# A change to a kernel

A Trainium2 kernel in raw Bass. Each change is traced through the code before it is run; then its result is given, and at the end why.

## The inputs

From the reference program:

~~~python
D_MODEL = 1024
BATCH = 1
SEQ = 2048
DEPTH = 1
CHUNK = 64
Q_BLOCK = 128
EPS = 1e-6
N_HEADS_A = 8
N_KV_A = 2
HEAD_DIM = 64
ROT_DIM = HEAD_DIM // 4
ROPE_THETA = 500000.0
N_IDX_HEADS = 8
IDX_DIM = 32
IDX_ROT_DIM = IDX_DIM // 4
TOPK_MAX = 256
WIDTH_A = N_HEADS_A * HEAD_DIM
POOL_WINDOWS = (2, 4, 8, 16)
N_POOL_GROUPS = 4
POOL_GROUP_DIM = 128
WIDTH_B = N_POOL_GROUPS * POOL_GROUP_DIM
N_BRANCHES = 2
SPLIT_SIZES = (
    WIDTH_A,
    N_KV_A * HEAD_DIM,
    N_KV_A * HEAD_DIM,
    N_IDX_HEADS * IDX_DIM,
    IDX_DIM,
    N_IDX_HEADS,
    WIDTH_A,
    WIDTH_B,
    WIDTH_B,
    N_BRANCHES * D_MODEL,
)
D_IN = int(sum(SPLIT_SIZES))
SPLIT_POINTS = [int(s) for s in np.cumsum(SPLIT_SIZES)[:-1]]
N_Q_HEADS = 8
N_KV_HEADS = 2
GQ = N_Q_HEADS // N_KV_HEADS
WINDOW = 128
BLOCK = 128
ROPE_THETA_2 = 10000.0
D_A = N_Q_HEADS * HEAD_DIM
D_KV = N_KV_HEADS * HEAD_DIM
CHUNK_2 = 128
N_GROUPS = 4
D_B = D_MODEL // 2
GROUP_W = D_B // N_GROUPS
NEG = -1e30
def setup_inputs(seed=0):
    out = dict(first_inputs(seed))
    for name, value in second_inputs(seed + 1).items():
        if name != "x":
            out[name + "_2"] = value
    return out
def setup_inputs(seed=0):
    import zlib
    import numpy as np
    out = dict(_drawn_inputs(seed))
    spreads = {}
    factors = {'norm_g': 5.422,
     'merge_bias': 8.0,
     'q_norm_g': 8.0,
     'k_norm_g': 8.0,
     'g_post_2': 33.744,
     'sinks_2': 200.0,
     'ln_v_g_2': 64.0,
     'ln_v_b_2': 200.0,
     'b_ada_2': 8.0,
     'g_pre_2': 8.0,
     'b_s_2': 33.89,
     'w_proj_a_2': 6.49}
    for name, (base, spread) in spreads.items():
        noise = np.random.default_rng([zlib.crc32(name.encode()), seed]).standard_normal(out[name].shape)
        drawn = base * np.exp(spread * noise) if base else spread * noise
        out[name] = __import__('jax').numpy.asarray(drawn.astype(out[name].dtype))
    for name, factor in factors.items():
        out[name] = (out[name] * factor).astype(out[name].dtype)
    return out
~~~

## The kernel

This version passes the check below. Parts that the changes do not touch are left out, as marked.

~~~python
from contextlib import ExitStack
import numpy as np
import concourse.bass as bass
from concourse import mybir
ALU = mybir.AluOpType
ACT = mybir.ActivationFunctionType
F32 = mybir.dt.float32
F32R = mybir.dt.float32r
BF16 = mybir.dt.bfloat16
F16 = mybir.dt.float16
I32 = mybir.dt.int32
U32 = mybir.dt.uint32
AX = mybir.AxisListType.X
DS = bass.ds
P = 128
# ... lines 16 to 19 left out
BANK = 512
# ... lines 21 to 36 left out
Q2, K2, V2, ZA2, UB2, VB2, ZB2, GA2 = 0, 512, 640, 768, 1280, 1792, 2304, 2816
# ... lines 38 to 44 left out
    for theta, half in FREQS:
        out.append(np.float32(theta) ** (-np.arange(half, dtype=np.float32) / np.float32(half)))
    return [float(v) for v in np.concatenate(out)]
class Counter:
    def __init__(self, eng, sem, base=0):
        self.eng, self.sem, self.base, self.n = eng, sem, base, 0
    def __call__(self, ins):
        ins.then_inc(self.sem, 1)
        self.n += 1
        self.eng.wait_ge(self.sem, self.base + self.n)
def f32(ap):
    return ap.bitcast(F32)
# ... lines 57 to 63 left out
def constants(c, sb, sem):
# ... lines 65 to 92 left out
    def rows_waited(eng):
        eng.wait_ge(rows_loaded, 16 * 7)
# ... lines 95 to 157 left out
KH = KD // 2
Y11, S1, S2, Y12, S3, S4, Y22 = range(7)
READ = (Y11, Y12, Y22, S1, S2, S3, S4)
NEEDED = (Y11, S1, S2, Y12, S4, S3, Y22)
def apart(i):
    return (i % 2 * (T // 2) + i // 2) * P
def token_blocks(c, stack, tag):
    sb, _, _ = c.alloc(stack, tag)
    low, high = [], []
    for m in range(7):
# ... lines 168 to 173 stand in the diff
        raw = []
        for m in range(7):
            raw.append(sb(f"raw{m}", [P, KH, BANK], F32))
            sb(f"beside{m}", [P, KH, BANK], F32)
        return raw, sb("w_raw", [P, 2, KD, P], F32)
def load_token_block(c, sp, half, b):
    sp.dma_start(c.h_raw[b][:], c.h2[READ.index(b), :, :, half * BANK:(half + 1) * BANK].rearrange("k p t -> p k t")
                 ).then_inc(c.h2_loaded[b], 16)
def load_pair(c, sp, *columns):
    for j, col in enumerate(columns):
        sp.dma_start(c.w2_raw[:, j], c.w_in_2[0, :, col:col + P].rearrange("(k p) n -> p k n", p=P)).then_inc(c.w2_loaded, 16)
OPEN = 4
RING = KD + KD // 2
def merge_raw(c, tag):
    with ExitStack() as shared:
        sb, _, _ = c.alloc(shared, tag)
        return sb("w_raw", [P, KD, D], F32), sb("in_raw", [P, RING, BANK], F32)
NQ = 3
def first_keys(c, stack, tag):
    sb, _, _ = c.alloc(stack, tag)
# ... lines 194 to 204 left out
    sp.dma_start(v[:, 4 * n:4 * n + 4].rearrange("p t g w -> p t (g w)"), c.v1[4 * n:4 * n + 4].rearrange("t p n -> p t n")
                 ).then_inc(c.v_loaded, 16)
def load_merge_weights(c, sp, n, second, landed):
# ... lines 208 to 218 stand in the diff
    def step(u):
        for offset, stage in stages:
            t = u - offset
            if 0 <= t < T:
                stage(t, t % 2, t // 2)
    for u in range(first):
        step(u)
        if u == 1 and weights:
            weights()
        if u == 2 and later:
            later()
    if eng is not None:
        with eng.Fori(0, turns) as i:
# ... lines 232 to 242 left out
def phase_tokens(c, stack, second):
    SCALE, H, PROJECT, HEADS, PACK, TURN = range(6)
    nc = c.nc
    sb, ps, sem = c.alloc(stack, "t2" if second else "t1")
# ... lines 247 to 252 left out
        half = HD // 2
    else:
        pieces = [(0, 0, 3 * THIRD)]
        banks = [(b * THIRD, b * BANK, THIRD) for b in range(3)]
        width = 3 * THIRD
        half = HD // 8
# ... lines 259 to 264 stand in the diff
    w_lo = sb("w_lo", [P, KD, width], F32R)
    x_in = sb("x_in", [P, 2, D], F32)
    xs = sb("xs", [P, 2, D], F32)
# ... lines 268 to 280 left out
    if second:
# ... lines 282 to 289 left out
        h_sums = sb("h_sums", [P, 4, KH, P], F32)
# ... lines 291 to 320 left out
    def done(eng, name, t):
        eng.wait_ge(s[name], t + 1 + SEED)
    def reuse(eng, name, t, depth):
        eng.wait_ge(s[name], t + 1 + SEED - depth)
# ... lines 325 to 328 left out
    def rotate(step, x, tmp, t, lo, n, heads):
# ... lines 330 to 335 left out
        nc.vector.tensor_tensor(a, tmp[:, 0], tmp[:, 1], ALU.subtract)
# ... lines 337 to 341 left out
    with nc.Block() as block:
        @block.sync
        def _(sp):
# ... lines 345 to 372 left out
            def store_h(t, slot, used):
                if second:
# ... lines 375 to 378 left out
                    else:
                        sp.dma_start(c.h2[2, :, :, DS(used * P, P)].rearrange("k p t -> p k t"), h32[:, slot, KH:]
# ... lines 381 to 409 left out
                                 f32(qiT[:, slot]).rearrange("p h t -> p (h t)")).then_inc(out_stored[slot], 16)
            def ahead(turn):
                if turn == H + 1:
# ... lines 413 to 422 stand in the diff
                rows_waited(sp)
            for slot in (0, 1):
                sp.wait_ge(h_stored[slot], 16 * (1 + (second and slot)) * T // 2)
# ... lines 426 to 428 left out
        def _(pool):
# ... lines 430 to 450 left out
            def h_low(t, slot, used):
                done(pool, "hi_done", t)
                nc.gpsimd.tensor_tensor(hT[:, slot, 1], h32[:, slot if second else 0], f32(hT[:, slot, 0]), ALU.subtract
# ... lines 454 to 471 left out
            def pack_low(t, slot, used):
                done(pool, "pack_hi", t)
                for g in range(NKV):
                    last = nc.gpsimd.tensor_tensor(k_pack[:, g, 1], spread(qn[:, slot, NH + g, :], 1, 2), f32(k_pack[:, g, 0]),
                                                   ALU.subtract)
                last.then_inc(s["lo_pool"], 1)
            if second:
                pipeline(pool, [(SCALE, inverse_norm), (H, h_low), (PACK, pack_low), (HEADS, head_norms)], setup_masks)
            else:
                pipeline(pool, [(SCALE, inverse_norm), (HEADS, head_norms), (H, h_low), (PACK, pack_low)], setup_masks)
        @block.scalar
        def _(act):
            def split_weights():
                for k in range(KD):
                    act.wait_ge(w_loaded[k], 16 * len(pieces))
                    nc.scalar.activation(w_hi[:, k, :], w_raw[:, k, :], ACT.Copy).then_inc(w_hi_done, 1)
            def setup_high():
                if second:
                    act.wait_ge(setup_pe, 1)
                    nc.scalar.activation(wsT[:, 0], pk_ps[:, 0:4, :], ACT.Copy).then_inc(setup_pe, 1)
# ... lines 492 to 499 left out
            def h_high(t, slot, used):
# ... lines 501 to 504 left out
                nc.scalar.activation(hT[:, slot, 0], h32[:, slot if second else 0], ACT.Copy).then_inc(s["hi_done"], 1)
            def projected(t, slot, used):
# ... lines 507 to 510 left out
                if second:
                    nc.scalar.activation(pj[:, slot, 0:768], pj_ps[:, 0:768], ACT.Copy)
                    nc.scalar.activation(pj[:, slot, 768:1280], pj_ps[:, 1024:1536], ACT.Gelu
                                         ).then_inc(s["pj_done"], 1)
                else:
                    nc.scalar.activation(pj[:, slot, :].rearrange("p (b w) -> p b w", b=3),
                                         pj_ps[:].rearrange("p (b w) -> p b w", b=3)[:, :, 0:THIRD], ACT.Copy
# ... lines 518 to 530 left out
            def pack_high(t, slot, used):
# ... lines 532 to 536 left out
                nc.scalar.activation(q_pack[:, :, 0, :], qn[:, slot, 0:NH, :], ACT.Copy)
                nc.scalar.activation(k_pack[:, :, 0], spread(qn[:, slot, NH:QK, :], 2, 2), ACT.Copy)
                values = pj[:, slot, V1:V1 + NKV * HD].rearrange("p (g w) -> p g w", g=NKV)
                last = nc.scalar.activation(v[:, slot], values, ACT.Copy)
                if not second:
                    qi = pj[:, slot, QI1:KI1].rearrange("p (h w) -> p h w", h=IH)
                    nc.scalar.activation(qi_pack[:, :, :, 0, :], spread(qi, 2, 2), ACT.Copy)
                    last = nc.scalar.activation(ki_pack[:, 0], spread(pj[:, slot, KI1:WI1], 1, 2), ACT.Copy)
                last.then_inc(s["pack_hi"], 1)
            def spatial_high(t, slot, used):
                done(act, "vn_done", t)
                reuse(act, "turned_b", t, 1)
                nc.scalar.activation(vn[:, 0], gv[:], ACT.Copy).then_inc(s["vnhi_done"], 1)
            def turned_q(t, slot, used):
# ... lines 551 to 553 left out
                nc.scalar.activation(qT[:, slot], pk_ps[:, 0:NH, :], ACT.Copy).then_inc(s["out_act_a"], 1)
            def turned_qi(t, slot, used):
                done(act, "turned_b", t)
                nc.scalar.activation(qiT[:, slot], pk_ps[:, 0:IH, :], ACT.Copy).then_inc(s["out_act_b"], 1)
# ... lines 558 to 563 stand in the diff
        @block.vector
        def _(dve):
            if not second:
                frequencies(dve)
            def split_weights():
                for k in range(KD):
                    dve.wait_ge(w_hi_done, k + 1)
                    nc.vector.tensor_tensor(w_lo[:, k, :], w_raw[:, k, :], f32(w_hi[:, k, :]),
                                            ALU.subtract).then_inc(w_lo_done, 1)
            def setup_low():
                if second:
                    dve.wait_ge(setup_pe, 2)
                    nc.vector.tensor_tensor(wsT[:, 1], pk_ps[:, 0:4, :], f32(wsT[:, 0]), ALU.subtract).then_inc(setup_pe, 1)
# ... lines 577 to 603 left out
            def sum_tokens(t, slot, used):
# ... lines 605 to 610 left out
                y11, y12, y21, y22 = h32[:, 0, 0:KH], h32[:, 0, KH:], h32[:, 1, 0:KH], h32[:, 1, KH:]
                s1, s2, s3, s4 = [h_sums[:, b] for b in range(4)]
                nc.vector.tensor_tensor(s1, y21, y22, ALU.add)
                step(nc.vector.tensor_tensor(s3, y11, y21, ALU.subtract))
                step(nc.vector.tensor_tensor(s2, y22, s3, ALU.subtract))
                nc.vector.tensor_tensor(s4, y12, s2, ALU.subtract).then_inc(h_summed, 1)
# ... lines 617 to 619 left out
            def heads(t, slot, used):
# ... lines 621 to 624 left out
                if second:
# ... lines 626 to 638 left out
                    nc.vector.tensor_tensor(qs[:, :, 0:half], rot[:, 0], rot[:, 1], ALU.subtract)
# ... lines 640 to 663 left out
            def pack_low(t, slot, used):
# ... lines 665 to 667 left out
                if second:
                    nc.vector.tensor_tensor(q_pack[:, :, 1, :], qs[:, 0:NH, :], f32(q_pack[:, :, 0, :]), ALU.subtract)
                    done(dve, "vnhi_done", t)
                    nc.vector.tensor_tensor(vn[:, 1], gv[:], f32(vn[:, 0]), ALU.subtract).then_inc(s["lo_dve"], 1)
                else:
                    nc.vector.tensor_tensor(q_pack[:, :, 1, :], qs[:, 0:NH, :], f32(q_pack[:, :, 0, :]), ALU.subtract)
                    qi3 = pj[:, slot, QI1:KI1].rearrange("p (h w) -> p h w", h=IH)
                    nc.vector.tensor_tensor(qi_pack[:, :, :, 1, :], spread(qi3, 2, 2), f32(qi_pack[:, :, :, 0, :]),
                                            ALU.subtract)
                    nc.vector.tensor_tensor(ki_pack[:, 1], spread(pj[:, slot, KI1:WI1], 1, 2), f32(ki_pack[:, 0]),
                                            ALU.subtract).then_inc(s["lo_dve"], 1)
# ... lines 679 to 687 left out
                                            ).then_inc(s["out_dve_b"], 1)
                else:
                    nc.vector.tensor_copy(kiT[:, slot], pk_ps[:, IH, :]).then_inc(s["out_dve_b"], 1)
# ... lines 691 to 696 stand in the diff
        @block.tensor
        def _(pe):
            def turn_spatial():
# ... lines 700 to 759 left out
            pipeline(pe, [(TURN, turn_heads), (H, turn_x), (PROJECT, project_first), (TURN, turn_rest), (PROJECT, project_rest)])
# ... lines 761 to 769 left out
def phase_first(c, stack):
    nc = c.nc
    sb, ps, sem = c.alloc(stack, "p1")
# ... lines 773 to 784 left out
        half, at = divmod(n, N_HALF)
# ... lines 786 to 798 left out
    HEADS = [[(b, i, k0, min(KEYS, (i + 1) * P - k0), h) for b, i in enumerate(tiles) for k0 in range(0, (i + 1) * P, KEYS)
# ... lines 800 to 823 left out
    with ExitStack() as shared:
        c.first_keys = first_keys(c, shared, "a1n")
# ... lines 826 to 863 left out
    def wait_freed(eng, n):
        if unit_of(n)[3] == "z":
            eng.wait_ge(mul_done, zs(n + 1))
        else:
            eng.wait_ge(evac_done, n + 1)
    def wait_split(eng, m):
        eng.wait_ge(w_lo_done[m % SLOTS_W], m // SLOTS_W + 1)
    with nc.Block() as block:
        @block.sync
        def _(sp):
# ... lines 874 to 942 left out
            for b in range(-2, NB):
# ... lines 944 to 947 left out
                elif last + b < N_UNITS:
# ... lines 949 to 960 left out
        def _(pool):
# ... lines 962 to 964 left out
            for m in range(2 * CHUNKS):
                if not in_index(m):
# ... lines 967 to 970 left out
                    for k in range(0, KD, 2):
                        last = nc.gpsimd.tensor_tensor(w_lo[:, m % SLOTS_W, k:k + 2], w_raw[:, m % 2, k:k + 2],
                                                       f32(w_hi[:, m % SLOTS_W, k:k + 2]), ALU.subtract)
                    last.then_inc(w_lo_done[m % SLOTS_W], 1)
        @block.scalar
        def _(act):
            def split(m):
# ... lines 978 to 980 left out
                nc.scalar.activation(w_hi[:, m % SLOTS_W], w_raw[:, m % 2], ACT.Copy).then_inc(w_hi_done, 1)
            def unit(n):
# ... lines 983 to 988 left out
                if kind == "u":
                    nc.scalar.activation(o_sb[:, n % NO], pr[n % NPR][:], ACT.Copy).then_inc(evac_done, 1)
# ... lines 991 to 1042 left out
        def _(dve):
# ... lines 1044 to 1130 left out
            def mask_keep(half, b, step):
# ... lines 1132 to 1134 left out
                nc.vector.scalar_tensor_tensor(out=keep[:, 0:n], in0=ranks[:, 0:n], scalar=room[:, b:b + 1], in1=side[:, e % 2, 0:n],
                                               op0=ALU.is_le, op1=ALU.subtract).then_inc(tied, 1)
# ... lines 1137 to 1220 left out
def phase_attention(c, stack):
    nc = c.nc
    sb, ps, sem = c.alloc(stack, "a1")
    PAIRS = REP // 2
# ... lines 1225 to 1227 left out
    c.merge_raw = merge_raw(c, "r1")
# ... lines 1229 to 1242 left out
    aT = sb("aT", [P, 2, PAIRS, P], F32)
# ... lines 1244 to 1256 left out
    scored, read, maxed, negated, exped = sem("scored"), sem("read"), sem("maxed"), sem("negated"), sem("exped")
# ... lines 1258 to 1265 left out
    SCALE = HD ** -0.5
# ... lines 1267 to 1276 left out
    N_TURNS = len(TURNS)
# ... lines 1278 to 1310 left out
        for turn, (i, _) in enumerate(TURNS):
# ... lines 1312 to 1326 left out
    SCORES_AT, EXPS_AT, INVERTS_AT = feeding()
# ... lines 1328 to 1332 left out
        turn, j = TILES[m]
# ... lines 1334 to 1340 left out
    with nc.Block() as block:
# ... lines 1342 to 1530 left out
        def _(act):
# ... lines 1532 to 1542 left out
            def copy_keys(n):
# ... lines 1544 to 1546 left out
                nc.scalar.activation(pt[:, n % NPT], t_ps[n % NT][:], ACT.Copy).then_inc(copied, 1)
# ... lines 1548 to 1634 left out
def phase_output(c, stack, second):
    nc = c.nc
    sb, ps, sem = c.alloc(stack, "o2" if second else "o1")
# ... lines 1638 to 1662 left out
    w_landed, a_landed = c.ahead[second]
    w_loaded, w_hi_done, w_lo_done = w_landed + [sem(f"w_loaded{n}") for n in range(OPEN, KD)], sem("w_hi_done"), sem("w_lo_done")
    raw_loaded = a_landed + [sem(f"raw_loaded{x}") for x in range(KB, RING)]
# ... lines 1666 to 1697 left out
    def wait_low(eng, x):
        if x in ON_DVE:
            eng.wait_ge(lo_done[0], ON_DVE.index(x) + 1)
        else:
            eng.wait_ge(lo_done[1], x + 1 - sum(y in ON_DVE for y in range(x)))
# ... lines 1703 to 1706 left out
    with nc.Block() as block:
# ... lines 1708 to 1796 left out
        def _(pool):
            def low(t):
                pool.wait_ge(y_hi_done, t + 1)
                nc.gpsimd.tensor_tensor(y_lo[:, t % 2], tile(t), f32(y_hi[:, t % 2]), ALU.subtract).then_inc(y_lo_done, 1)
# ... lines 1801 to 1807 left out
            for k in range(1, KD - 1, 2):
                pool.wait_ge(wo_hi_done, k + 1)
                nc.gpsimd.tensor_tensor(part(w_lo, k), part(w_raw, k), f32(part(w_hi, k)), ALU.subtract
# ... lines 1811 to 1821 left out
        def _(act):
            def high(t):
# ... lines 1824 to 1828 left out
                nc.scalar.activation(y_hi[:, t % 2], tile(t), ACT.Copy).then_inc(y_hi_done, 1)
            def high_weights(n):
                act.wait_ge(w_loaded[n], 32)
                nc.scalar.activation(part(w_hi, n), part(w_raw, n), ACT.Copy).then_inc(w_hi_done, 1)
            high_weights(0)
            for x in range(GROUPS * KD):
# ... lines 1835 to 1842 left out
                elif x < RING:
# ... lines 1844 to 1851 left out
                nc.scalar.activation(in_hi[:, x % RING], raw(x), ACT.Copy).then_inc(hi_done, 1)
            high(0)
            high(1)
            for k in range(KD):
                act.wait_ge(wo_loaded[k], 16)
                nc.scalar.activation(part(w_hi, k), part(w_raw, k), ACT.Copy).then_inc(wo_hi_done, 1)
# ... lines 1858 to 1869 left out
        def _(dve):
            def low_weights(k):
                dve.wait_ge(wo_hi_done, k + 1)
                nc.vector.tensor_tensor(part(w_lo, k), part(w_raw, k), f32(part(w_hi, k)), ALU.subtract
                                        ).then_inc(wo_lo_done[k], 1)
            def low_merge(n):
                dve.wait_ge(w_hi_done, n + 1)
                nc.vector.tensor_tensor(part(w_lo, n), part(w_raw, n), f32(part(w_hi, n)), ALU.subtract).then_inc(w_lo_done, 1)
            def low_input(x):
                dve.wait_ge(hi_done, x + 1)
                nc.vector.tensor_tensor(in_lo[:, x], raw(x), f32(in_hi[:, x]), ALU.subtract).then_inc(lo_done[0], 1)
            step = Counter(dve, chain)
            def pool(r, g):
# ... lines 1883 to 1888 left out
                else:
                    step(nc.vector.tensor_tensor_scan(run, u[:, HALO:], u[:, HALO - width:HALO - width + BANK],
                                                      carry[:, g:g + 1] if r else 0.0, ALU.add, ALU.subtract))
# ... lines 1892 to 1896 left out
                step(nc.vector.scalar_tensor_tensor(out=u[:, HALO:], in0=run, scalar=1.0 / width, in1=u[:, HALO:],
                                                    op0=ALU.mult, op1=ALU.subtract))
# ... lines 1899 to 1975 left out
        def _(pe):
            def branch(u, half):
                tg, dc = divmod(u, KD)
                cols = slice(dc * P, (dc + 1) * P)
# ... lines 1980 to 1993 left out
            def pool_map(r, g):
# ... lines 1995 to 1998 left out
                elif r:
# ... lines 2000 to 2030 left out
            for t in range(T):
# ... lines 2032 to 2038 left out
                for j, k in order:
                    o, cols = b_ps[t % NO][:, j], slice(j * KB, (j + 1) * KB)
# ... lines 2041 to 2047 left out
def phase_second(c, stack):
    nc = c.nc
    sb, ps, sem = c.alloc(stack, "p2")
    w_dram = c.w_in_2
    KINDS = [("z", 0), ("z", 2)] + [("b", k) for k in range(4)] + [("g", k) for k in range(0, GATES, 2)]
    N_KINDS = len(KINDS)
    N_PAIRS = 2 * N_KINDS
    PRODUCTS = 7
    N_HALF = N_KINDS * PRODUCTS
    N = N_PAIRS * PRODUCTS
    P1, P5, P6, P2, P7, P3, P4 = range(PRODUCTS)
    X11, X22, X12, X21 = range(4)
    SLOTS_W, NX, NSIG = 6, 6, 2
    def order_of(p):
        before = [(p - 1, P4)] if p else []
        return [(p, P1)] + before + [(p, x) for x in (P5, P6, P2, P3, P7)]
    SEQUENCE = [product for p in range(N_PAIRS) for product in order_of(p)] + [(N_PAIRS - 1, P4)]
    AT = {product: q for q, product in enumerate(SEQUENCE)}
    def start(p):
        return PRODUCTS * p - 1
    def kind_of(p):
        return KINDS[p % N_KINDS]
    def column(p, j):
# ... lines 2071 to 2073 left out
        return (ZA2 if kind == "z" else GA2) + (k + j) * P
# ... lines 2075 to 2093 left out
    HALF_PAIRS = REP // 2
    WIN = 2 * P
    TURNS = [(i, g) for i in range(T) for g in range(NKV)]
    N_TURNS = len(TURNS)
    HALF_TURNS = N_TURNS // 2
# ... lines 2099 to 2106 stand in the diff
        return sum(len(key_tiles(i)) for i, _ in TURNS[:turn])
# ... lines 2108 to 2117 stand in the diff
    w_sum = []
    with ExitStack() as shared:
        for n in range(SLOTS_W):
            w_sum.append(c.alloc(shared, "p2s")[0](f"w_sum{n}", [P, KH, P], F32))
    w_lo = [sb(f"w_lo{n}", [P, KH, P], F32R) for n in range(SLOTS_W)]
    w_last = sb("w_last", [P, KH, P], F32)
# ... lines 2124 to 2139 left out
    aT = sb("aT", [P, 2, HALF_PAIRS, P], F32)
    pr = [ps(f"pr{n}", [P, BANK]) for n in range(3)]
    s_ps = ps("s_ps", [P, REP, WIN])
# ... lines 2143 to 2149 stand in the diff
    stored = [sem(f"stored{n}") for n in range(NX)]
    sv_loaded = [sem("sv_even"), sem("sv_odd")]
    tile_loaded, z_loaded = [sem("tile_even"), sem("tile_odd")], [sem("zl_even"), sem("zl_odd")]
    a_stored = [sem("as_even"), sem("as_odd")]
    scored, read, peaked, negated, exped = sem("scored"), sem("read"), sem("peaked"), sem("negated"), sem("exped")
# ... lines 2155 to 2158 left out
    SIGNED = [(p, x) for p in range(N_PAIRS) for x in {"z": (X11, X12, X22, X21), "b": (X12, X22), "g": ()}[kind_of(p)[0]]]
    def wait_signed(eng, n):
        p, x = SIGNED[n]
        if kind_of(p)[0] == "z":
            eng.wait_ge(finished, finished_at(p, x))
        else:
            eng.wait_ge(signed, 2 * pairs_before(p, "b") + 1 + (x == X22))
    SPLIT_STEPS = {P1: -2, P5: -1, P6: 0, P2: 0, P3: 1, P7: 2, P4: 5}
    SPLITS = sorted((start(p) + (step if p or i else -4), i, p, pos) for p in range(N_PAIRS)
                    for i, (pos, step) in enumerate(SPLIT_STEPS.items()))
    SPLIT = {(p, pos): n for n, (_, _, p, pos) in enumerate(SPLITS)}
    SUM_STEPS = {P5: -1, P6: 0, P7: 1}
    SUMMED = {P5: 1, P6: 2, P4: 2, P7: 3}
    def splits_at(q):
        return [(p, pos) for at, _, p, pos in SPLITS if at == q]
    def sums_at(q):
        return [(p, pos) for p in range(max(0, q // PRODUCTS - 1), min(N_PAIRS, q // PRODUCTS + 3))
                for pos, step in SUM_STEPS.items() if start(p) + step == q]
    def raw_weights(pos):
        return {P1: w_raw[:, 0, 0:KH], P2: w_raw[:, 0, KH:], P3: w_raw[:, 1, KH:], P4: w_last[:]}.get(pos)
    def pairs_at(q, *after):
        return [p for p in range(N_PAIRS) if any(q == AT[p, pos] + lag for pos, lag in after)]
    def token_steps(q, lead):
        steps = []
# ... lines 2183 to 2189 stand in the diff
        n = item(p, x) - NX
        if n >= 0:
            before, y = divmod(n, 4)
            if is_u(before, y):
                eng.wait_ge(finished, finished_at(before, X12 if y == X11 else X22))
            else:
                eng.wait_ge(stored[n % NX], 16 * stores_before(n + NX))
    def wait_complete(eng, p, x):
        if kind_of(p)[0] == "g":
            eng.wait_ge(acted, acted_at(p, x))
        else:
            eng.wait_ge(finished, finished_at(p, x))
    def wait_block(eng, n):
        if n >= SLOTS_W:
            eng.wait_ge(product_done, n - SLOTS_W + 1)
    with nc.Block() as block:
        @block.sync
        def _(sp):
            def load_w(p):
                sp.wait_ge(w_summed, 3 * p)
                sp.wait_ge(w_lo_done, SPLIT[p - 1, P3] + 1)
                load_pair(c, sp, column(p, 0), column(p, 1))
# ... lines 2212 to 2245 left out
            def store_a(turn):
                i, g = TURNS[turn]
                sp.wait_ge(gated, turn + 1)
                sp.dma_start(c.aT[2 * g:2 * g + 2, :, apart(i):apart(i) + P].rearrange("c p t -> p c t"), aT[:, turn % 2]
                             ).then_inc(a_stored[turn % 2], 16)
            def stores(q):
                for p in pairs_at(q, (P2, 3), (P2, 4)):
                    if q == AT[p, P2] + (3 if kind_of(p)[0] == "g" else 4):
                        store(p, X11)
                for p in pairs_at(q, (P3, 3), (P3, 4), (P3, 5)):
                    if q == AT[p, P3] + {"g": 3, "z": 4, "b": 5}[kind_of(p)[0]]:
                        store(p, X12)
                for p in pairs_at(q, (P4, 2)):
                    if kind_of(p)[0] != "b":
                        store(p, X22)
                for p in pairs_at(q, (P4, 2), (P4, 3)):
                    if q == AT[p, P4] + (2 if kind_of(p)[0] == "g" else 3):
                        store(p, X21)
                for p in pairs_at(q, (P4, 4)):
# ... lines 2265 to 2268 left out
            for q in range(N + 5):
                if q % PRODUCTS == 2 and (q + 1) // PRODUCTS + 1 < N_PAIRS:
                    load_w((q + 1) // PRODUCTS + 1)
                stores(q)
                for p in pairs_at(q, (P6, 1)):
# ... lines 2274 to 2284 stand in the diff
                turn = turn_at(q, SCORES_AT + 4)
                if turn is not None:
                    load_z(turn)
                turn = turn_at(q, WEIGH_AT + 1)
                if turn is not None:
                    store_a(turn)
            for n in range(NX):
                sp.wait_ge(stored[n], 16 * stores_before(4 * N_PAIRS + (n - 4 * N_PAIRS) % NX))
# ... lines 2293 to 2295 left out
        def _(pool):
            def low_weights(p, pos):
                n = AT[p, pos] % SLOTS_W
# ... lines 2299 to 2309 stand in the diff
                nc.gpsimd.tensor_tensor(prob[:, s, :, lo:], prob[:, s, :, lo:], spread(inv[:, s], 2, WIN - lo), ALU.mult
                                        ).then_inc(normed, 1)
            for q in range(-5, N):
                for p, pos in splits_at(q):
# ... lines 2314 to 2320 stand in the diff
        @block.scalar
        def _(act):
            def high_weights(p, pos):
                n = AT[p, pos]
                if pos in SUMMED:
                    act.wait_ge(w_summed, 3 * p + SUMMED[pos])
                else:
                    act.wait_ge(w_loaded, 32 * (p + 1))
# ... lines 2329 to 2339 stand in the diff
                act.wait_ge(product_done, q + 1)
                wait_free(act, p, x)
                nc.scalar.activation(slot(p, x), pr[b if x == X22 else a][:], ACT.Copy).then_inc(kept, 1)
            def act_on(p, x):
                kind = kind_of(p)[0]
                if x == X21:
                    act.wait_ge(product_done, AT[p, P4] + 1)
# ... lines 2347 to 2354 left out
                elif kind == "g":
# ... lines 2356 to 2370 left out
            def copy_keys(turn):
                for j in range(len(key_tiles(TURNS[turn][0]))):
# ... lines 2373 to 2376 left out
                    nc.scalar.activation(pt[:, n % NT], t_ps[n % 2][:], ACT.Copy).then_inc(copied, 1)
            for q in range(-5, N + 3):
                for x, pos in ((X11, P1), (X22, P5), (X12, P6)):
                    for p in pairs_at(q, (pos, 1)):
                        keep(p, x)
                for x, pos, lag in ((X11, P2, 2), (X12, P3, 2), (X22, P7, 2), (X21, P4, 1)):
                    for p in pairs_at(q, (pos, lag)):
                        act_on(p, x)
                for pos in range(PRODUCTS):
                    if q == AT[N_KINDS - 1, pos] + 1:
                        act.wait_ge(product_done, q)
                        load_token_block(c, act, 1, pos)
# ... lines 2389 to 2395 stand in the diff
                turn = turn_at(q, SCORES_AT + 1)
                if turn is not None:
                    exponentials(turn)
        @block.vector
        def _(dve):
            step = Counter(dve, chain_w)
            def sum_weights(p, pos):
                n = AT[p, pos]
                w11, w12, w21, w22 = w_raw[:, 0, 0:KH], w_raw[:, 1, 0:KH], w_raw[:, 0, KH:], w_raw[:, 1, KH:]
# ... lines 2405 to 2407 left out
                if pos == P5:
                    ins = nc.vector.tensor_tensor(out, w12, w11, ALU.subtract)
                elif pos == P7:
                    ins = nc.vector.tensor_tensor(out, w22, w12, ALU.subtract)
                else:
                    step(nc.vector.tensor_tensor(out, w22, w12, ALU.subtract))
                    step(nc.vector.tensor_tensor(out, out, w11, ALU.add))
                    if p:
# ... lines 2416 to 2426 stand in the diff
                bank = {X11: third, X22: a, X12: b}[x]
                dve.wait_ge(product_done, q + 1)
                dve.wait_ge(kept, 3 * p + 1 + (X11, X22, X12).index(x))
# ... lines 2430 to 2454 left out
            def scores(turn):
# ... lines 2456 to 2470 left out
                nc.vector.tensor_tensor(sink_d[:, s], sink, peak[:, s], ALU.subtract)
# ... lines 2472 to 2478 left out
            def finish(turn):
# ... lines 2480 to 2484 left out
                nc.vector.tensor_tensor(aT[:, s].rearrange("p c t -> p (c t)"), o_ps[:], z[:, s].rearrange("p c t -> p (c t)"),
                                        ALU.mult).then_inc(gated, 1)
            for q in range(-5, N + 5):
                for x, pos in ((X11, P2), (X12, P3), (X22, P7)):
# ... lines 2489 to 2492 left out
                for x, pos, lag in ((X11, P2, 3), (X12, P3, 3), (X22, P7, 3), (X21, P4, 2)):
                    for p in pairs_at(q, (pos, lag)):
                        finish_first(p, x)
                for x, pos, lag in ((X12, P3, 4), (X22, P4, 3)):
                    for p in pairs_at(q, (pos, lag)):
                        finish_second(p, x)
                turn = turn_at(q, SCORES_AT)
                if turn is not None:
                    scores(turn)
                turn = turn_at(q, SCORES_AT + 2)
                if turn is not None:
# ... lines 2504 to 2510 stand in the diff
        @block.tensor
        def _(pe):
            def product(q):
# ... lines 2514 to 2516 left out
                bank = {P1: a, P5: b, P6: a, P2: third, P7: a, P3: b, P4: a}[pos]
                if pos == P1 and p:
                    pe.wait_ge(added, 3 * (p - 1) + 1)
                elif pos == P5 and p:
                    pe.wait_ge(added, 3 * (p - 1) + 2)
                elif pos == P6:
                    pe.wait_ge(kept, 3 * p + 1)
                elif pos == P2 and p:
# ... lines 2525 to 2528 left out
                elif pos == P3:
                    pe.wait_ge(kept, 3 * p + 2)
                elif pos == P7:
                    pe.wait_ge(kept, 3 * p + 3)
                elif pos == P4:
# ... lines 2534 to 2536 left out
                opens = pos in (P1, P5, P2)
                for k in range(KH):
                    if p % N_KINDS == 0 and k % 2 == 0:
                        pe.wait_ge(h_lo_done[pos], 2 * half + k // 2 + 1)
                    hi, lo = h_high[pos][:, k], h_low[pos][:, k]
# ... lines 2542 to 2544 left out
                    last = nc.tensor.matmul(pr[bank][:], wl, hi, start=False, stop=k == KH - 1, skip_group_check=True)
                last.then_inc(product_done, 1)
# ... lines 2547 to 2569 left out
            def weigh(turn):
# ... lines 2571 to 2574 left out
                for j, kt in enumerate(tiles):
# ... lines 2576 to 2578 left out
                    for half, p in ((0, slice(0, HD)), (1, slice(HD, P))):
# ... lines 2580 to 2582 left out
            for q in range(N):
                turn = turn_at(q, KEYS_AT)
                if turn is not None:
                    turn_keys(turn)
                turn = turn_at(q, WEIGH_AT)
                if turn is not None:
                    weigh(turn)
                turn = turn_at(q, SCORES_AT)
# ... lines 2591 to 2594 left out
def build_program(nc, ins, out):
# ... lines 2596 to 2600 left out
    def alloc(stack, prefix):
        def sb(name, shape, dt):
            return stack.enter_context(nc.sbuf_tensor(f"{prefix}_{name}", shape, dt))
        def ps(name, shape):
            return stack.enter_context(nc.psum_tensor(f"{prefix}_{name}", shape, F32))
        def sem(name):
            return nc.alloc_semaphore(f"{prefix}_{name}")
# ... lines 2608 to 2613 left out
    c.h2 = dram("s_h2", [7, KH, P, SEQ // 2])
# ... lines 2615 to 2622 left out
    c.zuT = dram("s_zuT", [12, P, SEQ])
    c.gT = dram("s_gT", [16, P, SEQ])
    c.aT = dram("s_aT", [4, P, SEQ])
    c.bT = dram("s_bT", [4, P, SEQ])
# ... lines 2627 to 2632 stand in the diff
                [nc.alloc_semaphore(f"a_landed{second}{n}") for n in range(OPEN)]) for second in range(2)]
    with ExitStack() as keep:
        sb, _, _ = alloc(keep, "keep")
        c.ident = sb("ident", [P, P], F32)
# ... lines 2637 to 2646 left out
        for name, shape in (("lnv", (2, BANK)), ("sin", (T, NF)), ("cos", (T, NF)), ("qk_g", (NH + NKV, HD))):
# ... lines 2648 to 2652 left out
            elif name == "sin":
                c.sin = view
            elif name == "cos":
# ... lines 2656 to 2672 left out
        for name in PHASES:
            with nc.cleanup_on_exit(), ExitStack() as stack:
                steps[name](c, stack)
# ... lines 2676 to 2678 left out
def kernel(**inputs):
# ... lines 2680 to 2683 left out
    for name in INPUTS:
        a = np.ascontiguousarray(inputs[name])
# ... lines 2686 to 2691 left out
~~~

## The check

Each version is built for the chip and then run in the instruction-level simulator with its race detector on. The run must end, and the outputs must be finite and agree with the reference within bounds. A version can fail by a data race, a semaphore race, a deadlock, NaN or inf, wrong values, a read of memory that it has not written, or a refusal by the build. The simulator fills memory that was never written with NaN and refuses most reads of bytes that still belong to an earlier tile.

## Change 1, to the kernel above

~~~diff
--- before.py
+++ after.py
@@ -168,6 +168,17 @@
         low.append(sb(f"low{m}", [P, KH, BANK], F32R))
         high.append(sb(f"high{m}", [P, KH, BANK], F32R))
     return low, high
+def high_tokens(c, act, half, b):
+    act.wait_ge(c.h2_loaded[b], 16 * (half + 1))
+    for k in range(2):
+        ks = slice(2 * k, 2 * k + 2)
+        act.activation(c.h_high[b][:, ks], c.h_raw[b][:, ks], ACT.Copy).then_inc(c.h_hi_done[b], 1)
+def low_tokens(c, eng, half, b):
+    for k in range(2):
+        ks = slice(2 * k, 2 * k + 2)
+        eng.wait_ge(c.h_hi_done[b], 2 * half + k + 1)
+        eng.tensor_tensor(c.h_low[b][:, ks], c.h_raw[b][:, ks], f32(c.h_high[b][:, ks]), ALU.subtract
+                         ).then_inc(c.h_lo_done[b], 1)
 def token_raw(c, tag):
     with ExitStack() as shared:
         sb, _, _ = c.alloc(shared, tag)
@@ -208,11 +219,13 @@
     for half, w in enumerate((c.w_proj_a_2, c.w_proj_b_2) if second else (c.w_branch_a, c.w_branch_b)):
         sp.dma_start(c.merge_raw[0][:, half * KD // 2:(half + 1) * KD // 2, n * P:(n + 1) * P],
                      w[0, :, n * P:(n + 1) * P].rearrange("(k p) n -> p k n", p=P)).then_inc(landed, 16)
-def load_merge_ahead(c, sp, second):
+def load_merge_ahead(c, sp, second, weights=True, inputs=True):
     w_landed, a_landed = c.ahead[second]
     for n in range(OPEN):
-        load_merge_weights(c, sp, n, second, w_landed[n])
-        sp.dma_start(c.merge_raw[1][:, n], c.aT[n][:, 0:BANK]).then_inc(a_landed[n], 16)
+        if weights:
+            load_merge_weights(c, sp, n, second, w_landed[n])
+        if inputs:
+            sp.dma_start(c.merge_raw[1][:, n], c.aT[n][:, 0:BANK]).then_inc(a_landed[n], 16)
 def pipeline(eng, stages, weights=None, later=None, ending=None):
     first = max(offset for offset, _ in stages)
     turns = (T - first) // 2
@@ -259,6 +272,8 @@
     QK = NH + NKV
     if second:
         c.h_raw, c.w2_raw = token_raw(c, "t2n")
+        with ExitStack() as shared:
+            c.h_low, c.h_high = token_blocks(c, shared, "t2h")
     w_hi = sb("w_hi", [P, KD, width], F32R)
     with ExitStack() as shared:
         w_raw = c.alloc(shared, "t2r" if second else "t1r")[0]("w_raw", [P, KD, width], F32)
@@ -413,10 +428,12 @@
                     done(sp, "proj_done", T - 1)
                     for slot in (0, 1):
                         sp.wait_ge(h_stored[slot], 16 * (1 + slot) * T // 2)
-                    for b in NEEDED:
+                    load_token_block(c, sp, 0, Y11)
+                    load_token_block(c, sp, 0, S1)
+                    load_pair(c, sp, ZA2, ZA2 + P)
+                elif turn == TURN - 1:
+                    for b in NEEDED[2:]:
                         load_token_block(c, sp, 0, b)
-                        if b == Y11:
-                            load_pair(c, sp, ZA2, ZA2 + P)
             pipeline(None, [(SCALE - 1, next_x), (TURN, store_turned), (H, store_h),
                             (PACK, store_v)], ending=ahead if second else None)
             if not second:
@@ -558,6 +575,8 @@
             if second:
                 pipeline(act, [(TURN, turned_q), (SCALE, squares), (H, h_high), (PACK, spatial_high), (PACK, pack_high),
                                (HEADS, head_squares), (PROJECT, projected)], split_weights, setup_high)
+                for b in (Y11, S1):
+                    high_tokens(c, nc.scalar, 0, b)
             else:
                 pipeline(act, [(TURN, turned_q), (HEADS, head_squares), (SCALE, squares), (H, h_high), (TURN, turned_qi),
                                (PACK, pack_high), (PROJECT, projected)], split_weights, setup_high)
@@ -691,6 +710,8 @@
             if second:
                 pipeline(dve, [(TURN, turned_k), (PACK, spatial), (H, h), (SCALE, scaled), (TURN, turned_rest), (PACK, pack_low),
                                (HEADS, heads), (H, sum_tokens)], split_weights, setup_low)
+                for b in (Y11, S1):
+                    low_tokens(c, nc.vector, 0, b)
             else:
                 pipeline(dve, [(TURN, turned_k), (HEADS, sums), (H, h), (SCALE, scaled), (HEADS, heads), (TURN, turned_rest),
                                (PACK, pack_low)], split_weights, setup_low)
@@ -2099,8 +2120,8 @@
     SCALE = HD ** -0.5
     NT = 2
     SCORES_AT, EVERY = 10, 5
-    ON_POOL = (P7, P4)
-    KEYS_AT, WEIGH_AT = SCORES_AT + EVERY, SCORES_AT + EVERY + 2
+    ON_POOL = (P7,)
+    KEYS_AT, WEIGH_AT = SCORES_AT + EVERY + 1, SCORES_AT + EVERY + 3
     def key_tiles(i):
         return [i - 1, i] if i else [0]
     def keys_before(turn):
@@ -2108,10 +2129,11 @@
     def turn_at(q, first):
         half, at = divmod(q, N_HALF)
         r, rest = divmod(at - first, EVERY)
-        return half * HALF_TURNS + r if rest == 0 and 0 <= r < HALF_TURNS else None
+        return half * HALF_TURNS + r if q >= 0 and rest == 0 and 0 <= r < HALF_TURNS else None
     c.merge_raw = merge_raw(c, "r2")
     h_raw = c.h_raw
-    h_low, h_high = token_blocks(c, stack, "p2n")
+    sb("h_place", [P, 7, 2, KH, BANK], F32)
+    h_low, h_high, h_lo_done = c.h_low, c.h_high, c.h_lo_done
     sb("w_place", [P, 2, KD, P], F32)
     w_raw, w_loaded = c.w2_raw, c.w2_loaded
     w_hi = [sb(f"w_hi{n}", [P, KH, P], F32R) for n in range(SLOTS_W)]
@@ -2143,7 +2165,6 @@
     t_ps = [ps(f"t_ps{n}", [P, REP, P]) for n in range(2)]
     o_ps = ps("o_ps", [P, HALF_PAIRS * P])
     w_summed, w_hi_done, w_lo_done = sem("w_summed"), sem("w_hi_done"), sem("w_lo_done")
-    h_hi_done, h_lo_done = [sem(f"h_hi_done{b}") for b in range(7)], [sem(f"h_lo_done{b}") for b in range(7)]
     chain_w = sem("chain_w")
     product_done, kept, added, acted, signed = sem("product_done"), sem("kept"), sem("added"), sem("acted"), sem("signed")
     finished, half_done = sem("finished"), sem("half_done")
@@ -2183,7 +2204,7 @@
         for half in range(2):
             for pos in range(PRODUCTS):
                 n = AT[half * N_KINDS, pos]
-                if q == (n - PRODUCTS + lead + 3 if half else n - 5 + lead):
+                if (half or pos not in (P1, P5)) and q == (n - PRODUCTS + lead + 3 if half else n - 3 + lead):
                     steps.append((half, pos))
         return steps
     def wait_free(eng, p, x):
@@ -2274,11 +2295,14 @@
                     if kind_of(p)[0] == "b":
                         load_sv(p, X11)
                         load_sv(p, X21)
-                if q == AT[N_PAIRS - 1, P7] + 1:
+                if q == AT[N_PAIRS - 1, P5] + 1:
+                    sp.wait_ge(product_done, q)
+                    load_merge_ahead(c, sp, True, inputs=False)
+                if q == AT[N_PAIRS - 1, P6] + 1:
                     sp.wait_ge(product_done, q)
                     for s in (0, 1):
                         sp.wait_ge(a_stored[s], 16 * GROUPS * NKV // 2)
-                    load_merge_ahead(c, sp, True)
+                    load_merge_ahead(c, sp, True, weights=False)
                 turn = turn_at(q, SCORES_AT + 2)
                 if turn is not None and turn % 2 == 0 and 2 <= turn // 2 + 1 < T:
                     load_tile(turn // 2 + 1)
@@ -2299,11 +2323,6 @@
                 pool.wait_ge(w_hi_done, SPLIT[p, pos] + 1)
                 raw = w_sum[n][:] if raw_weights(pos) is None else raw_weights(pos)
                 nc.gpsimd.tensor_tensor(w_lo[n][:], raw, f32(w_hi[n][:]), ALU.subtract).then_inc(w_lo_done, 1)
-            def low_tokens(half, b):
-                for k in range(2):
-                    pool.wait_ge(h_hi_done[b], 2 * half + k + 1)
-                    nc.gpsimd.tensor_tensor(h_low[b][:, 2 * k:2 * k + 2], h_raw[b][:, 2 * k:2 * k + 2],
-                                            f32(h_high[b][:, 2 * k:2 * k + 2]), ALU.subtract).then_inc(h_lo_done[b], 1)
             def normalise(turn):
                 s, lo = turn % 2, 0 if TURNS[turn][0] else P
                 pool.wait_ge(inv_done, turn + 1)
@@ -2314,7 +2333,7 @@
                     low_weights(p, pos)
                 for half, pos in token_steps(q, 1):
                     if pos in ON_POOL:
-                        low_tokens(half, pos)
+                        low_tokens(c, nc.gpsimd, half, pos)
                 turn = turn_at(q, SCORES_AT + 2)
                 if turn is not None:
                     normalise(turn)
@@ -2329,11 +2348,6 @@
                 wait_block(act, n)
                 raw = w_sum[n % SLOTS_W][:] if raw_weights(pos) is None else raw_weights(pos)
                 nc.scalar.activation(w_hi[n % SLOTS_W][:], raw, ACT.Copy).then_inc(w_hi_done, 1)
-            def high_tokens(half, b):
-                act.wait_ge(c.h2_loaded[b], 16 * (half + 1))
-                for k in range(2):
-                    nc.scalar.activation(h_high[b][:, 2 * k:2 * k + 2], h_raw[b][:, 2 * k:2 * k + 2], ACT.Copy
-                                         ).then_inc(h_hi_done[b], 1)
             def keep(p, x):
                 q = AT[p, (P1, P5, P6)[x]]
                 a, b, _ = banks(p)
@@ -2389,7 +2403,7 @@
                 for p, pos in splits_at(q):
                     high_weights(p, pos)
                 for half, pos in token_steps(q, 0):
-                    high_tokens(half, pos)
+                    high_tokens(c, nc.scalar, half, pos)
                 turn = turn_at(q, KEYS_AT)
                 if turn is not None:
                     copy_keys(turn)
@@ -2416,11 +2430,6 @@
                         dve.wait_ge(w_lo_done, SPLIT[p - 1, P4] + 1)
                     ins = nc.vector.tensor_tensor(w_last[:], w21, out, ALU.subtract)
                 ins.then_inc(w_summed, 1)
-            def low_tokens(half, b):
-                for k in range(2):
-                    dve.wait_ge(h_hi_done[b], 2 * half + k + 1)
-                    nc.vector.tensor_tensor(h_low[b][:, 2 * k:2 * k + 2], h_raw[b][:, 2 * k:2 * k + 2],
-                                            f32(h_high[b][:, 2 * k:2 * k + 2]), ALU.subtract).then_inc(h_lo_done[b], 1)
             def add(p, x):
                 a, b, third = banks(p)
                 q = AT[p, {X11: P2, X22: P7, X12: P3}[x]]
@@ -2504,7 +2513,7 @@
                     invert(turn)
                 for half, pos in token_steps(q, 1):
                     if pos not in ON_POOL:
-                        low_tokens(half, pos)
+                        low_tokens(c, nc.vector, half, pos)
                 turn = turn_at(q, WEIGH_AT)
                 if turn is not None:
                     finish(turn)
@@ -2627,6 +2636,8 @@
     c.x = c.x.rearrange("o s d -> (o s) d")
     c.k_loaded, c.v_loaded = nc.alloc_semaphore("k_loaded"), nc.alloc_semaphore("v_loaded")
     c.h2_loaded = [nc.alloc_semaphore(f"h2_loaded{b}") for b in range(7)]
+    c.h_hi_done = [nc.alloc_semaphore(f"h_hi_done{b}") for b in range(7)]
+    c.h_lo_done = [nc.alloc_semaphore(f"h_lo_done{b}") for b in range(7)]
     c.w2_loaded = nc.alloc_semaphore("w2_loaded")
     c.q_loaded = [nc.alloc_semaphore(f"q_loaded{n}") for n in range(NQ)]
     c.ahead = [([nc.alloc_semaphore(f"w_landed{second}{n}") for n in range(OPEN)],
~~~

### Trace

1. The hunks in order.
- `high_tokens`, `low_tokens` become module functions on `c.h_raw/h_high/h_low/h_hi_done/h_lo_done`.
- `load_merge_ahead` gains `weights`, `inputs`.
- `phase_tokens(second)` builds the blocks under prefix `t2h`.
- Token loads split: Y11, S1 and the weight pair at turn `H + 1`, five blocks at `TURN - 1`.
- Scalar and vector convert Y11 and S1 at the end of t2.
- p2: `ON_POOL = (P7,)`, KEYS_AT 15→16, WEIGH_AT 17→18, guard `q >= 0`, placeholder `h_place`, semaphores moved to global, `token_steps` retimed.
- Merge loads: weights after the last P5, inputs after the last P6. Local converters are removed and their calls redirected.

2. Addresses. One block is KH*BANK*4 = 4*512*4 = 8 KiB. `token_raw` places raw0 at 0, beside0 at 8, raw1 at 16, beside1 at 24 KiB, up to 112, then w_raw at 112-120. The `shared` stack closes, so `token_blocks` starts at the same base: low0 at 0 (on raw0), high0 at 8 (on beside0), low1 at 16, high1 at 24. `h_place` is 7*2*4*512*4 = 114688 bytes, the same 112 KiB the old `p2n` blocks took, so `w_place` and what follows keep their addresses. Nothing grows.

3. Do the new t2 writes hit live data? For the second pass pj spans 1280 columns; with that width `w_hi` is 8*1280*4 = 40 KiB at 0-40. The blocks converted early occupy 0-32, all inside `w_hi`. Its last reader is the projection of tile T-1. The sync engine runs `done(sp, "proj_done", T - 1)`, then the loads, then `h2_loaded[b]` reaches 16, and `act.wait_ge(c.h2_loaded[b], 16 * (half + 1))` follows. So both the DMA into raw and the scalar write into high come after that projection. Closed.

4. In-place conversion: low0 lies on raw0. Scalar reads raw slice 0:2 and increments `h_hi_done` to 1; vector waits for 1 and then overwrites that slice. Slice 2:4 goes with 2. Each element is read at the address it is written to. The wait also orders the vector read of high. Closed.

5. Does anyone in t2 stall? Y11 and S1 are loaded at sync turn 2, and both converters come after the whole `pipeline`, so sync's later `store_turned` inputs are produced first. Turn 4 must be reached: sync's largest offset is TURN = 5, and a tail that ends at 4 or at 5 contains 4. The loop that calls `ending` is left out. The five late loads come after the old point in the same queue program, behind the same waits for `h_stored` and `proj_done`. A full increment of 16 marks landed data, as the Trainium skill's DMA page says, and each block has its own semaphore.

6. Calls pass `nc.scalar`, `nc.vector` and `nc.gpsimd` as the engine that waits. The Bass notes wait with `nc.vector.wait_ge`, so that is a legal form. Operands are SBUF fp32 in and F32R out, as in the removed functions.

7. Token steps, half 0. SEQUENCE gives AT for p=0: P1 0, P5 1, P6 2, P2 3, P3 4, P7 5, P4 7. Lead 0 is q = n-3: P6 -1, P2 0, P3 1, P7 2, P4 4. Lead 1 is one later: 0, 1, 2, 3, 5. Each low is placed before its product's q. P1 and P5 are skipped, and t2 left their counters at 2. The tensor engine waits `2 * half + k // 2 + 1` = 1, 2: met. In half 1 every position runs and gives 3, 4, met exactly by 2+2 increments. The semaphores live outside `cleanup_on_exit`'s phase scope like `h2_loaded`, which already carries counts across.

8. Half 1: gT has 16 rows, so GATES = 16, N_KINDS = 2+4+8 = 14, N_HALF = 98, N_PAIRS = 28, N = 196. The reload is issued at AT[13,pos]+1 = n-6 after `product_done`; high is at n-4, low at n-3. P4 moves from pool to vector; its wait is `h_hi_done[6]`, fed by scalar one q earlier, and scalar does not need that low. No cycle.

9. Attention timing. HALF_TURNS = 16. Last scores in a half at 10+75 = 85, keys 91, weigh 93, store 94, all below 98. At q = -5, divmod gives at = 93, and 93-18 = 75 would yield r = 15 and turn -1; the `q >= 0` guard stops it. At q = 196..200 `at` is 0..4, so r is negative. A middle turn: scores(0) 10, exp 11, invert and normalise 12, scores(1) 15, keys(0) 16, weigh(0) 18, scores(2) 20. `prob` slot 0 is rewritten from 20, after keys(0). pt is refilled by copy_keys(1) at 21, after weigh(0) at 18. At q = 16 scalar does copy_keys(0), then exponentials(1); tensor's keys(0) needs `normed` from q = 12. No cycle.

10. Could `load_tile` now block sync too long? It is issued at 12+10i. If its tile was last used by turn 2i-1, that weigh is at 13+10i. That weigh needs finish(2i-2) at 8+10i, whose z load is at 4+10i, and copy_keys at 11+10i. None depends on sync work after 12+10i. A withheld `load_w` at 13+10i first stops scalar at about 15+10i, and store reuse has at least 3 q of slack. The wait inside `load_tile` is left out, but this placement leaves no cycle.

11. Merge loads. For p=27, start = 188: P1 188, (26,P4) 189, P5 190, P6 191, P2 192, P3 193, P7 194. Weights at q = 191 wait `product_done` 191, so products up to 190 are complete. They write merge_raw[0], 8*1024*4 = 32 KiB at 0-32, exactly blocks Y11 and S1, read last by P1 and P5. Inputs at q = 192 wait 192, so P6 is done; four slots of 2 KiB cover 32-40, which is low2 (S2), read last by P6. Y12 at 48 is untouched. Both fit.

12. At q = 192 the input load precedes `store_a(31)`, whose q is 98+19+75 = 192. Does the wait `16 * GROUPS * NKV // 2` need turn 31? GROUPS is not printed; in_raw holds BANK tokens per entry, so 2048/512 = 4 and the value is 64, four stores per slot. It would hang only if it meant all 16. Columns 0:BANK hold tiles 0, 2, 4, 6, turns up to 13. Does 64 order those? Not by itself. Sync has passed `gated` for turn 30, however, and the aT slots are reused every two turns, so finish must come after the earlier stores; its wait is in left-out lines. The loads move three q earlier, far behind turn 13.

13. Landing counts: w_landed[n] gets two DMAs (32) and a_landed[n] one (16), same as before. The first-pass call keeps both defaults. Fourteen semaphores now live through every phase against the 256 on the core, of which some are reserved; the total cannot be formed.

14. Weighing: no fault is found. The riskiest accesses are the early high/low writes over `w_hi`, closed by `done(sp, "proj_done", T - 1)` ahead of the loads, and the merge inputs over S2, closed by `sp.wait_ge(product_done, q)` at q = 192. What remains open is the unprinted GROUPS and the semaphore total. The forecast is a pass.

Verdict before the run: it passes the check (chance of passing: 86 in 100).

### Result

The version passed the check. It also gave the right result on a Trainium2 chip.

## Why change 1 passed

A near version read memory that it had not written, or went out of bounds:

~~~text
RuntimeError: Attempt to read data for psum tensor p2_o_ps (id: 31) accessed memory that's potentially conflicting with
  - t2_pk_ps (line 2614, 
~~~

From that version to this one:

~~~diff
--- before.py
+++ after.py
@@ -2130,5 +2130,5 @@
         half, at = divmod(q, N_HALF)
         r, rest = divmod(at - first, EVERY)
-        return half * HALF_TURNS + r if rest == 0 and 0 <= r < HALF_TURNS else None
+        return half * HALF_TURNS + r if q >= 0 and rest == 0 and 0 <= r < HALF_TURNS else None
     c.merge_raw = merge_raw(c, "r2")
     h_raw = c.h_raw
~~~

The easiest break was the retimed attention schedule. `WEIGH_AT` went from 17 to 18, and pool, scalar and vector run `range(-5, ...)`. At q = -5 the code gives `divmod(-5, 98)` = (-1, 93); 93 - 18 = 75, so r = 15, and `half * HALF_TURNS + r` is -16 + 15 = -1. Of these three engines only vector asks `turn_at(q, WEIGH_AT)`, so `finish(-1)` would multiply `o_ps` into `aT` before any `weigh` wrote it. `if q >= 0 and rest == 0` returns None instead.

The near version lacks only that term. Its message names `p2_o_ps`, still holding bytes of `t2_pk_ps`. The message does not name the instruction; the read in `finish` is the likely one, its waits being in left-out lines. The rule on the read comes from the check and the message; the arithmetic comes from the code.

With 17, at = 93 to 97 gives 76 to 80: only 80 divides by 5, and r = 16 is refused. The old constant avoided the case by one step. Offsets 10, 11, 12 and 16 give no valid r there either.

The early token conversion holds through `done(sp, "proj_done", T - 1)` before the loads, and the P1 and P5 counters, 2 each, meet the first half's waits.

The trace in hindsight. Step 9 decided it: it found turn -1 at q = -5 and the guard that stops it, without following it to `finish` and `o_ps`. Step 14 names other accesses as the riskiest. The recount holds: 75, r = 15, last weigh 93, reload at n-6, merge loads at 191 and 192, last store 192. Step 10 rests on the left-out wait in `load_tile`, and its "at least 3 q of slack" is a guess. Step 12 rests on the unprinted GROUPS and on finish's left-out wait; step 5 on the loop that calls `ending`; step 8 infers GATES from `gT`; step 3 infers the width. The pass settles that the wait in step 12 does not hang and that the semaphores of step 13 fit.

To carry over. When a schedule offset changes in a helper that uses `divmod` on a loop index starting below zero, evaluate it at each negative index for each offset, since the wrapped remainder can name a valid turn before any data exists.
